# A change to a kernel

A Trainium2 kernel in raw Bass. Each change is traced through the code before it is run; then its result is given, and at the end why.

## The inputs

From the reference program:

~~~python
D_MODEL = 1024
BATCH = 1
SEQ = 256
DEPTH = 1
MEM_LEN = 256
HEAD_DIM = 64
N_HEADS = D_MODEL // HEAD_DIM
N_KV_GROUPS = 4
HEADS_PER_GROUP = N_HEADS // N_KV_GROUPS
CMP_BLOCK = 32
CMP_STRIDE = 16
SEL_BLOCK = 64
SEL_TOP_N = 16
WINDOW = 512
Q_BLOCK = 128
SEL_Q_CHUNK = 16
CONV_CH = D_MODEL
CONV_WIDTH = 31
X_HEADS = 4
X_HEAD_DIM = D_MODEL // X_HEADS
D_FF = int(math.ceil(8 * D_MODEL / 3 / 256)) * 256
REL_BUCKETS = 32
REL_MAX_DIST = 128
EPS = 1e-6
SPLIT_SIZES = (
    2 * CONV_CH,
    N_HEADS * HEAD_DIM,
    N_KV_GROUPS * HEAD_DIM,
    N_KV_GROUPS * HEAD_DIM,
    N_KV_GROUPS * HEAD_DIM,
    N_KV_GROUPS * HEAD_DIM,
    N_KV_GROUPS * HEAD_DIM,
    N_KV_GROUPS * HEAD_DIM,
    3 * N_HEADS,
    D_MODEL,
    D_MODEL,
)
N_IN = sum(SPLIT_SIZES)
SPLIT_POINTS = tuple(int(v) for v in np.cumsum(SPLIT_SIZES)[:-1])
D_MIX = D_MODEL
D_A = D_MIX // 2
D_B = D_MIX - D_A
A_GROUPS = 8
A_GROUP_DIM = D_A // A_GROUPS
CHUNK = 128
B_HEADS = 8
N_KEYS = 128
def setup_inputs(seed=0):
    out = dict(first_inputs(seed))
    for name, value in second_inputs(seed + 1).items():
        if name != "x":
            out[name + "_2"] = value
    return out
def setup_inputs(seed=0):
    import zlib
    import numpy as np
    out = dict(_drawn_inputs(seed))
    spreads = {}
    factors = {'norm_mix_g': 3.104,
     'conv_ln_g': 2.726,
     'norm_x_g': 6.649,
     'ln_v_g_2': 10.55,
     'ln_v_b_2': 9.861,
     'b_spatial_2': 10.412,
     'out_norm_a_g_2': 10.774,
     'out_norm_b_g_2': 10.305,
     'norm2_g_2': 9.936,
     'final_norm_g_2': 8.178,
     'conv_dw_b': 3.234,
     'conv_ln_b': 4.726,
     'norm_ffn_g': 4.305}
    for name, (base, spread) in spreads.items():
        noise = np.random.default_rng([zlib.crc32(name.encode()), seed]).standard_normal(out[name].shape)
        drawn = base * np.exp(spread * noise) if base else spread * noise
        out[name] = __import__('jax').numpy.asarray(drawn.astype(out[name].dtype))
    for name, factor in factors.items():
        out[name] = (out[name] * factor).astype(out[name].dtype)
    return out
~~~

## The kernel

This version passes the check below. Parts that the changes do not touch are left out, as marked.

~~~python
from contextlib import ExitStack
import math
import numpy as np
import concourse.bass as bass
from concourse import mybir
F32 = mybir.dt.float32
F32R = mybir.dt.float32r
U32 = mybir.dt.uint32
ALU = mybir.AluOpType
ACT = mybir.ActivationFunctionType
AX = mybir.AxisListType.X
# ... lines 12 to 18 stand in the diff
EPS = 1e-6
NEG = -1e30
MAX_FLOOR = -1e29
G, R, HD = 4, 4, 64
NH = G * R
CONV_W = 31
CMP_BLOCK, CMP_STRIDE = 32, 16
NCMP = (S - CMP_BLOCK) // CMP_STRIDE + 1
XH, XHD = 4, 256
FC = 22
H2, HD2 = 8, 64
PH, TOPK, NK = 8, 16, 128
NEXP = 128
EARLY = NEXP // 2
TB = 4
BLOCKS = S // TB
STAGES = [("xk", 8), ("xv", 8), ("kc", 2), ("vc", 2), ("uconv", 16), ("q", 8), ("ks", 2), ("kw", 2), ("gates", 1), ("v", 4),
          ("gattn", 8), ("gconv", 8), ("pwout", 16), ("xq", 8), ("xo", 8),
          ("ffn", 3 * FC), ("va", 4), ("q2", 4), ("k2", 4), ("ua", 4), ("v2", 4), ("wout2", 8),
          ("wq2", 2 * PH), ("expert_u", NEXP), ("expert_v", NEXP)]
FIRST, UNITS = {}, 0
HEADS_ALONE = (5, 10, 15)
GATE_UNITS = 16 - len(HEADS_ALONE)
PWOUT = [(0, 0), (0, 1), (0, 2), (1, 0), (0, 3), (1, 1), (0, 4), (1, 2), (0, 5), (1, 3), (0, 6), (1, 4), (0, 7), (1, 5), (1, 6), (1, 7)]
for _name, _n in STAGES:
    FIRST[_name] = UNITS
    UNITS += _n
(G_MIX, G_X, G_FFN, G_FINAL, G_NORM1, G_NORM2, CONV_B, CONV_LNG, CONV_LNB, G_OUT2, G_BOTH) = range(11)
def build(nc, stream, xT_d, memT_d, cols_d, dw_d, onehot_d, relb_d, pos_d, w1_d, w2_d, ident_d, iota_d,
          lnv_d, rope_d, wsT_d, bs_d, lc_d, skT_d, fg_d, out_d):
    ctx = ExitStack()
    with ctx:
        def sb(name, shape, dt=F32):
            return ctx.enter_context(nc.sbuf_tensor(name, shape, dt))
        def sem(name):
            return ctx.enter_context(nc.semaphore(name))
# ... lines 55 to 91 left out
        bias = at(17408, NH, 384)
# ... lines 93 to 100 left out
        cmid = at(32040, 2, G * NCMP)
        posterm = at(32160, 2)
        kcmp = at(32164, 2 * NCMP)
        gates = at(32194, 3, NH, TT)
# ... lines 105 to 109 left out
        onehot = at(6144, 512)
        relb = at(6656, NH)
        brow = at(6688, 512)
# ... lines 113 to 125 left out
        tmpA = at(18432, TT, 512)
        tmpB = at(19456, TT, 512)
        prob2 = at(20480, 2, 512)
        pT2 = at(21504, 8, 512)
        rinv8 = at(13480, 8, 2)
        qq = at(16384, 2 * PH, S)
        eq = at(16384, P, TOPK)
        prod = at(18432, PH, TOPK, TOPK)
        sc = at(20480, TT, 2 * PH, NK)
        cand = at(20480, TT * PH, TOPK, TOPK)
        rest = at(24576, 256)
        val = at(24832, TT, PH, 2, TOPK)
        idx = at(25344, TT, PH, 2, TOPK).bitcast(U32)
        idxf = at(25856, TT, PH, 2, TOPK)
        cval = at(26368, TT * PH, TOPK)
        cidx = at(26624, TT * PH, TOPK).bitcast(U32)
        cpart = at(26880, 2, TT * PH * TOPK).bitcast(U32)
        cpartf = at(27392, 2, TT * PH * TOPK)
        pick = at(27904, 3, TT, PH * TOPK)
        psm = at(28672, TT * PH)
        iota = at(28688, P)
        skT = at(28816, 2, P)
        iota_k = sb("iota_k", [P, P])
        wall = at(0, P, S)
        act_hot = act2[:].rearrange("p a (b i) -> p (a b) i", i=NEXP)
        std_hot = std[:].rearrange("p (b i) -> p b i", i=NEXP)
        row_hot = [[act_hot[:, j, :] for j in range(TB)], [std_hot[:, 0, :], std_hot[:, 1, :], ident[:], ones[:]]]
        fin = at(0, TT, D)
# ... lines 154 to 160 stand in the diff
        unit_done = sem("unit_done")
        bank_free = [sem(f"bank_free{b}") for b in range(8)]
        act_seq, dve_seq, pool_seq = sem("act_seq"), sem("dve_seq"), sem("pool_seq")
        consts_in, const2_in, lnv_in = sem("consts_in"), sem("const2_in"), sem("lnv_in")
        x_in, mem_in = sem("x_in"), [sem("mem_first"), sem("mem_second")]
        onehot_in = sem("onehot_in")
        w1_in = sem("w1_in")
        init = sem("init")
        norm_sq = sem("norm_sq")
        col_sum = sem("col_sum")
        col_std = sem("col_std")
        silu_done = sem("silu_done")
        ffn_prod = sem("ffn_prod")
        norm_sum = sem("norm_sum")
        norm_out = sem("norm_out")
        opnd_hi = sem("opnd_hi")
        opnd_ready = sem("opnd_ready")
        brow_done = sem("brow_done")
        brow_sb = sem("brow_sb")
        brow_out = sem("brow_out")
        bias_in = sem("bias_in")
        z_in = [sem("kc_shifted"), sem("vc_shifted")]
        gate_sig = sem("gate_sig")
        cmp_h = sem("cmp_h")
        cmp_o = sem("cmp_o")
        taps = sem("taps")
        scores = sem("scores")
        biased = sem("biased")
        exped = sem("exped")
        scale_ready = sem("scale_ready")
        scaled = sem("scaled")
        probsT = sem("probsT")
        attended = sem("attended")
        conv_sum = sem("conv_sum")
        conv_cent = sem("conv_cent")
        conv_sq = sem("conv_sq")
        csum_done = sem("csum_done")
        csum_seq = sem("csum_seq")
        y_split = sem("y_split")
        wout_bank = sem("wout_bank")
        conv_var = sem("conv_var")
        conv_ln = sem("conv_ln")
        conv_act = sem("conv_act")
        y_ready = sem("y_ready")
        xs = sem("xs")
        xs_max = sem("xs_max")
        xs_rinv = sem("xs_rinv")
        xs_scaled = sem("xs_scaled")
        xpt = sem("xpt")
        xo_done = sem("xo_done")
        xo_ready = sem("xo_ready")
        xo_bank = sem("xo_bank")
# ... lines 213 to 245 left out
        U = FIRST
# ... lines 247 to 255 left out
        def pwout_unit(kind, n):
            return U["pwout"] + PWOUT.index((kind, n))
# ... lines 258 to 262 left out
        def _(sp):
            def load(u, slot, guarded):
                if guarded:
                    sp.wait_ge(lo_ready, u - RING + 1)
                src = stream[u] if isinstance(u, int) else stream[bass.ds(u, 1)].rearrange("a p n -> p (a n)")
# ... lines 268 to 285 left out
        def _(pe):
# ... lines 287 to 303 left out
            def project_cols(u, b, name=None, first=None):
# ... lines 305 to 313 left out
                m.then_inc(unit_done, 1)
# ... lines 315 to 319 left out
            def row_unit(u0, j, b, first=None):
# ... lines 321 to 333 left out
                m.then_inc(unit_done, 1)
# ... lines 335 to 358 left out
            take(2, "brow")
            pe.matmul(bank[2][0:NH, :], relb[0:32], onehot[0:32], start=True, stop=True).then_inc(brow_done, 1)
            pe.wait_ge(init, 2)
            norm(N_MIX)
            project_rows(U["xv"], 0, "xv0")
            project_rows(U["xv"] + 4, 2, "xv1")
            for name in ("kc", "vc", "uconv", "q", "ks", "kw"):
# ... lines 366 to 372 left out
            for l in range(CMP_BLOCK // 2):
                for kv in range(2):
                    m = pe.matmul(bank[kv][kv * HD:(kv + 1) * HD, 0:(G + 1) * NCMP], w1[:, kv, l, :],
                                  z[kv][:, :, 2 * l:2 * l + CMP_STRIDE * (NCMP - 1) + 1:CMP_STRIDE],
# ... lines 377 to 381 left out
            pe.matmul(bank[2][:, 0:G * NCMP], w2[0:HD, 0, :], cmid[0:HD, 0, :], start=True, stop=True).then_inc(cmp_o, 1)
            drained(1)
            take(3, "vcmp")
            for g in range(G):
                m = pe.matmul(bank[3][0:NCMP, g * HD:(g + 1) * HD], cmid[HD:P, 1, g * NCMP:(g + 1) * NCMP], w2[HD:P, 1, 0:HD],
# ... lines 387 to 392 left out
            def nsa_scores(pair):
# ... lines 394 to 401 left out
                for t in range(TT):
                    for hh in (2 * pair, 2 * pair + 1):
                        c, r, g, gp = head(hh)
                        m = pe.matmul(bank[2 * (hh % 2)][:, 384 + t * NCMP:384 + (t + 1) * NCMP], qT[r, c, t * P:(t + 1) * P],
                                      kcmp[r, gp * NCMP:(gp + 1) * NCMP], start=True, stop=True)
                        if t == TT - 1:
                            m.then_inc(scores, 1)
            def nsa_transposes(hh):
                s = hh % 2
                pe.wait_ge(scaled, hh + 1)
                for b in range(2):
# ... lines 413 to 417 left out
                    m = pe.transpose(bank[4 + b][0:NCMP, 384:512], prob[:, s, 768 + b * NCMP:768 + (b + 1) * NCMP], ident[:])
                m.then_inc(probsT, 1)
            def nsa_values(pair):
# ... lines 421 to 434 left out
                for hh in both:
                    c, r, g, gp = head(hh)
                    pe.matmul(o[r, 0:S], vcmp[0:NCMP, gp, r], pT[0:NCMP, hh % 2, :, 384:512], start=False, stop=True,
# ... lines 438 to 441 left out
            for t in range(TT):
                t0 = slice(t * P, (t + 1) * P)
                take(4 + t, ("gates", t))
                for c in range(KC):
                    n0 = slice(c * P, c * P + 3 * NH)
                    o, s = bank[4 + t][:, 0:3 * NH], u % RING
# ... lines 448 to 450 left out
            m.then_inc(unit_done, 1)
# ... lines 452 to 456 left out
            for pair in range(NH // 2):
                nsa_transposes(2 * pair)
                if pair + 1 < NH // 2:
# ... lines 460 to 475 left out
            def rows_out(u, n, xh, xl, name, landed_bank):
# ... lines 477 to 486 left out
                m.then_inc(unit_done, 1)
            for kind, n in PWOUT:
                u = pwout_unit(kind, n)
                if kind == 0:
# ... lines 491 to 556 left out
            def ffn_up(u, slot, b, free, first=None):
# ... lines 558 to 566 left out
                m.then_inc(unit_done, 1)
            def ffn_down(u, slot, f, par, first=False, last=False):
# ... lines 569 to 576 left out
                m.then_inc(unit_done, 1)
# ... lines 578 to 714 left out
            def expert_up(u, slot, b, free, first=None):
# ... lines 716 to 723 left out
                m.then_inc(unit_done, 1)
# ... lines 725 to 759 left out
            def expert_down(u, slot, n, par, last=False):
# ... lines 761 to 763 left out
                    t0 = slice(t * P, (t + 1) * P)
                    for half in range(2):
                        n0 = slice(half * 512, (half + 1) * 512)
                        o = bank[2 * t + half][:, :]
                        pe.matmul(o, h_hi[:, par, t0], w_hi[:, slot, n0], start=False, stop=False, skip_group_check=True)
                        pe.matmul(o, h_hi[:, par, t0], w_lo[:, slot, n0], start=False, stop=False, skip_group_check=True)
                        m = pe.matmul(o, h_lo[:, par, t0], w_hi[:, slot, n0], start=False, stop=last, skip_group_check=True)
                    if last and t == 0:
                        m.then_inc(fin_bank, 1)
                m.then_inc(unit_done, 1)
            u0 = U["expert_v"]
            with pe.Fori(0, NEXP // RING - 1) as i:
                for k in range(RING):
                    expert_down(i * RING + (u0 + k), (u0 + k) % RING, i * RING + k, k % 2)
            for n in range(NEXP - RING, NEXP):
                expert_down(u0 + n, (u0 + n) % RING, n, n % 2, last=n == NEXP - 1)
        @block.gpsimd
        def _(pool):
            pool.wait_ge(mem_in[0], 16)
            pool.dma_start(xT, xT_d).then_inc(x_in, 16)
            pool.dma_start(onehot[0:32], onehot_d).then_inc(onehot_in, 16)
            pool.dma_start(relb[0:32], relb_d).then_inc(onehot_in, 16)
            pool.dma_start(cols[:, 0:10, :], cols_d).then_inc(consts_in, 16)
            pool.dma_start(ident[:], ident_d).then_inc(consts_in, 16)
            pool.dma_start(dw, dw_d).then_inc(consts_in, 16)
            pool.memset(ones[:], 1.0 / D).then_inc(init, 1)
            pool.memset(eps[:], EPS).then_inc(init, 1)
            pool.memset(vconv[:, :, 0:CONV_W - 1], 0.0).then_inc(init, 1)
            for kv in range(2):
# ... lines 793 to 807 stand in the diff
            pool.dma_start(w2[HD:P, 1, 0:HD], w2_d[1]).then_inc(w1_in, 16)
            for kv in range(2):
                pool.dma_start(z[kv][0:HD, G, 0:CMP_BLOCK], pos_d[kv]).then_inc(w1_in, 16)
                pool.dma_start(z[kv][HD:P, G, 0:CMP_BLOCK - 1], pos_d[kv][:, 1:CMP_BLOCK]).then_inc(w1_in, 16)
            for kv, (name, src) in enumerate((("kc", kcT), ("vc", vcT))):
                for j in range(2):
                    emptied(pool, (name, j))
                for odd in range(2):
# ... lines 816 to 823 stand in the diff
            for hh in range(NH):
                s = hh % 2
                pool.wait_ge(scale_ready, hh + 1)
                pool.wait_ge(exped, hh + 1)
                for b in range(3):
                    for t in range(TT):
                        n0, n1 = [(0, P), (P, 384)][t] if b < 2 else (t * NCMP, (t + 1) * NCMP)
# ... lines 831 to 836 stand in the diff
                        if pair == 0:
                            pool.tensor_tensor(csum, cacc[:, 0, :], cacc[:, 1, :], ALU.add).then_inc(csum_seq, 1)
                        else:
                            pool.wait_ge(csum_seq, 2 * pair - 1)
                            pool.tensor_tensor(csum, csum, cacc[:, 2 * pair, :], ALU.add).then_inc(csum_seq, 1)
                            pool.wait_ge(csum_seq, 2 * pair)
                            ins = pool.tensor_tensor(csum, csum, cacc[:, 2 * pair + 1, :], ALU.add)
                            ins.then_inc(csum_seq if pair < 3 else csum_done, 1)
            for h in range(XH):
                pool.wait_ge(xs_rinv, h + 1)
                emptied(pool, ("xs", h))
                for t in range(TT):
                    v = xprob[:, h % 2, t * S:(t + 1) * S]
                    ins = pool.tensor_scalar(v, v, rinv[:, h % 2, t:t + 1], 1.0, ALU.mult, ALU.mult)
                ins.then_inc(xs_scaled, 1)
            pool.wait_ge(norm_sum, 3)
            for dst, src in ((wsT, wsT_d), (rope, rope_d), (bs, bs_d), (lc, lc_d), (skT, skT_d), (iota, iota_d)):
                pool.dma_start(dst, src).then_inc(const2_in, 16)
            for n in range(2):
                pool.dma_start(lnv[:, n, :], lnv_d[n:n + 1, :].to_broadcast([P, 512])).then_inc(lnv_in, 16)
            for t in range(TT):
                emptied(pool, ("route", t))
            for n in range(BLOCKS):
                q = n % 2
                if n >= 2:
                    pool.wait_ge(wall_ps, n - 1)
                for j in range(TB):
                    token = slice(n * TB + j, n * TB + j + 1)
# ... lines 865 to 867 left out
            pool.dma_start(fg, fg_d.to_broadcast([P, D])).then_inc(fg_in, 16)
        @block.scalar
        def _(act):
            rounded, seq = [0], [0]
            def hi(u, slot):
                act.wait_ge(landed[slot], (u - slot) * (16 // RING) + 16)
                if not isinstance(u, int) or u >= RING:
                    act.wait_ge(unit_done, u - RING + 1)
                act.activation(w_hi[:, slot, :], raw[:, slot, :], ACT.Copy).then_inc(hi_ready, 1)
# ... lines 877 to 884 left out
            def from_unit(u):
                hi_to(u + RING)
                act.wait_ge(unit_done, u + 1)
            def copy_cols(name, n, dst, scale=1.0, func=ACT.Copy):
# ... lines 889 to 891 left out
            def copy_rows(name, first, dst, scale=1.0, func=ACT.Copy):
# ... lines 893 to 896 left out
            def norm(k, b=3):
                act.wait_ge(norm_sum, k + 1)
                act.activation(std[:], bank[b][:, 0:S], ACT.Sqrt, bias=eps[:, 0:1]).then_inc(bank_free[b], 1)
            def squares(c):
                act.activation(sq[:, c, :], xT[:, c, :], ACT.Square).then_inc(norm_sq, 1)
            def residual_squares(name):
                for j in range(KC):
                    hi_to(U[name] + j + RING)
                    emptied(act, (name, j))
                    squares(j)
            def scaled_operand(k, gain):
                operand(k, lambda c: xT[:, c, :], lambda c: None, scale=lambda c: cols[:, gain, c:c + 1])
            def operand(k, source, ready, first=0, scale=None):
                hi_to(FIRST_USE[k] + RING - 1)
                act.wait_ge(unit_done, FIRST_USE[k]) if FIRST_USE[k] else None
                for c in range(KC):
                    ready(c)
                    act.activation(a_hi[:, c, :], source(c), ACT.Copy, scale=1.0 if scale is None else scale(c))\
                       .then_inc(opnd_hi, 1)
            def normed_operand(k, n):
                operand(k, lambda c: hf[:, c, :], lambda c: act.wait_ge(norm_out, KC * n + c + 1))
            def row_std(v, n):
                act.wait_ge(stat_ready, n)
                act.activation(v, v, ACT.Sqrt, bias=eps[:, 0:1]).then_inc(stat_std, 1)
            for half in range(2):
                act.wait_ge(mem_in[half], 16)
                for c in range(half * KC // 2, (half + 1) * KC // 2):
                    act.activation(a_hi[:, c, :], hf[:, c, :], ACT.Copy).then_inc(opnd_hi, 1)
                hi_to(half + 1)
            hi_to(RING - 1)
            act.wait_ge(x_in, 16)
            act.activation(sq, xT, ACT.Square).then_inc(norm_sq, 1)
# ... lines 929 to 935 stand in the diff
                copy_rows(f"xv{half}", U["xv"] + 4 * half, [vx[:, t, half * 512:(half + 1) * 512] for t in range(TT)])
            act.wait_ge(consts_in, 48)
            normed_operand(O_MIX, 0)
            for name, dst in (("kc", kcT), ("vc", vcT)):
                for j in range(2):
                    copy_cols(name, j, dst[:, j, :])
            for j in range(KC):
                from_unit(U["uconv"] + 2 * j + 1)
                if j >= 2:
                    emptied(act, ("uconv", 2 * (j - 2)))
                b, _ = filled[("uconv", 2 * j + 1)]
                act.activation(act2[:, j % 2, :], bank[b][:, 0:S], ACT.Sigmoid).then_inc(bank_free[b], 1)
            for j in range(8):
                copy_cols("q", j, qT[:, j, :], scale=HD ** -0.5)
            for name, dst in (("ks", ksT), ("kw", kwT)):
                for j in range(2):
                    copy_cols(name, j, dst[:, j, :])
            for kv in range(2):
                act.wait_ge(cmp_h, kv + 1)
                r = slice(kv * HD, (kv + 1) * HD)
                after(act.activation(posterm[r, kv:kv + 1], bank[kv][r, G * NCMP:G * NCMP + 1], ACT.Copy))
                act.activation(cmid[r, kv, :], bank[kv][r, 0:G * NCMP], ACT.Silu, bias=posterm[r, kv:kv + 1])\
                   .then_inc(bank_free[kv], 1)
            act.wait_ge(cmp_o, 1)
            for odd in range(2):
                r = slice(odd * HD, (odd + 1) * HD)
                k4 = bank[2][r, 0:G * NCMP].rearrange("p (a o n) -> p a o n", a=2, o=2)[:, :, odd, :]
                ins = act.activation(kcmp[r, :].rearrange("p (a n) -> p a n", a=2), k4, ACT.Copy)
            ins.then_inc(bank_free[2], 1)
            act.wait_ge(cmp_o, 2)
            act.activation(vcmp[0:NCMP], bank[3][0:NCMP, 0:2 * P].rearrange("p (a b) -> p a b", a=2), ACT.Copy)\
               .then_inc(bank_free[3], 1)
            def nsa_exp(hh):
                s = hh % 2
                act.wait_ge(biased, hh + 1)
                for b in range(3):
                    for t in range(TT):
                        n0, n1 = [(0, P), (P, 384)][t] if b < 2 else (t * NCMP, (t + 1) * NCMP)
                        v = prob[:, s, 384 * b + n0:384 * b + n1]
                        k = 2 * b + t
                        ins = act.activation(v, v, ACT.Exp, bias=mx[:, s, k:k + 1], accum_out=sums[:, s, k:k + 1])
                ins.then_inc(exped, 1)
            from_unit(U["gates"])
            for t in range(TT):
                b, _ = filled[("gates", t)]
                act.activation(gates[:, :, :, t], bank[b][:, 0:3 * NH].rearrange("p (b h) -> p b h", b=3), ACT.Sigmoid)\
# ... lines 982 to 986 left out
            def gate_copy(n, b=7):
                act.wait_ge(unit_done, U["gattn"] + n + 1)
                dst = gatt[:, n, :] if n < KC else gcon[:, n - KC, :]
                act.activation(dst, bank[b][:, 0:S], ACT.Copy).then_inc(bank_free[b], 1)
            def probs_out(hh):
# ... lines 992 to 995 left out
                for b in range(2):
                    act.activation(pT[:, s, b, :], bank[4 + b][:, :], ACT.Copy).then_inc(bank_free[4 + b], 1)
            for pair in range(NH // 2):
# ... lines 999 to 1004 left out
                if pair + 1 < NH // 2:
# ... lines 1006 to 1008 left out
                if pair + 1 < NH // 2:
# ... lines 1010 to 1025 left out
            act.activation(std[:], bank[1][:, 0:S], ACT.Sqrt, bias=eps[:, 0:1]).then_inc(bank_free[1], 1)
            for c in range(KC):
                act.wait_ge(conv_ln, c + 1)
                act.activation(sq[:, c, :], hf[:, c, :], ACT.Silu, bias=cols[:, CONV_LNB, c:c + 1]).then_inc(conv_act, 1)
# ... lines 1030 to 1035 left out
            for i, (kind, n) in enumerate(PWOUT):
                hi_to(U["pwout"] + i + RING)
                if kind == 1 and n + 2 < KC or i == 1 or i == 2:
                    k = n + 2 if kind == 1 else i - 1
                    act.wait_ge(y_ready, k + 1)
                    if k >= 2:
                        act.wait_ge(unit_done, pwout_unit(1, k - 2) + 1)
                    act.activation(h_hi[:, k % 2, :], hf[:, k, :], ACT.Copy).then_inc(opnd_hi, 1)
            def tail_operand(name, k, gain, released):
                act.wait_ge(unit_done, FIRST_USE[k] - 1)
                for c in range(KC):
                    emptied(act, (name, c // 2))
                    if c == released:
                        act.wait_ge(unit_done, FIRST_USE[k])
                    act.activation(a_hi[:, c, :], xT[:, c, :], ACT.Copy, scale=cols[:, gain, c:c + 1]).then_inc(opnd_hi, 1)
# ... lines 1051 to 1053 left out
            def x_exp(h):
# ... lines 1055 to 1058 left out
                for t in range(TT):
                    ins = act.activation(xprob[:, s, t * S:(t + 1) * S], bank[6][:, t * S:(t + 1) * S], ACT.Exp,
                                         bias=mx[:, s, t:t + 1], accum_out=sums[:, s, t:t + 1])
                ins.then_inc(bank_free[6], 1)
            def x_copy(h):
# ... lines 1064 to 1066 left out
                act.activation(xpT[:, h % 2, :], bank[7][:, :], ACT.Copy).then_inc(bank_free[7], 1)
            def x_hi(h):
                for k in range(2):
# ... lines 1070 to 1072 left out
                    act.activation(dst[:, c, :], bank[(4 if h else 2) + k][:, 0:S], ACT.Copy).then_inc(opnd_hi, 1)
# ... lines 1074 to 1102 left out
            def ffn_hi(par, f):
                act.wait_ge(ffn_prod, f + 1)
                act.activation(h_hi[:, par, :], act2[:, par, :], ACT.Copy).then_inc(hid_hi, 1)
# ... lines 1106 to 1135 left out
            def copy_scaled(name, dst, col, func=ACT.Copy):
# ... lines 1137 to 1146 left out
            def rotated_copies(n):
                for half in range(2):
                    act.wait_ge(qk_t, 2 * n + half + 1)
                    act.activation(qk2T[:, n, 2 * half:2 * half + 2, :].rearrange("p a b -> p (a b)"), bank[6 + half][:, :],
                                   ACT.Copy).then_inc(bank_free[6 + half], 1)
# ... lines 1152 to 1154 left out
            def exp2(h):
                s = h % 2
                act.wait_ge(s2_biased, h + 1)
                for t in range(TT):
                    v = prob2[:, s, t * S:(t + 1) * S]
                    ins = act.activation(v, v, ACT.Exp, bias=mx[:, s, t:t + 1], accum_out=sums[:, s, t:t + 1])
                ins.then_inc(s2_exp, 1)
            def probs_copy(h):
                act.wait_ge(p2t, h + 1)
                act.activation(pT2[:, h, :], bank[5][:, :], ACT.Copy).then_inc(bank_free[5], 1)
            def mix_hi(half):
                for c in range(4 * half, 4 * half + 4):
                    act.wait_ge(mix_t, c + 1)
                    act.activation(a_hi[:, c, :], bank[c][:, 0:S], ACT.Copy, scale=cols[:, G_OUT2, c:c + 1]).then_inc(opnd_hi, 1)
# ... lines 1169 to 1189 left out
            def subkey_copy(hp):
                act.wait_ge(sk_s, hp + 1)
                b, _ = filled[("sk", hp)]
                act.activation(sc[:, :, hp, :], bank[b][:, 0:S].rearrange("p (t k) -> p t k", t=TT), ACT.Copy)\
                   .then_inc(bank_free[b], 1)
            for j in range(2 * PH):
                copy_cols("wq2", j, qq[:, j, :])
                if j == 1:
                    act.wait_ge(col_sum, 2)
                    act.activation(rcol, bank[6][:, 0:2 * TT:2], ACT.Sqrt, bias=eps[:, 0:1]).then_inc(bank_free[6], 1)
# ... lines 1200 to 1205 left out
            def early_gelu(i, k):
                u = u0 + k
                hi(i * RING + (u + 3), (u + 3) % RING)
                act.wait_ge(unit_done, i * RING + (u + 1))
                tile = wall[:, bass.ds(i * RING + k, 1), :].rearrange("p a t -> p (a t)")
# ... lines 1211 to 1217 left out
            for t in range(TT):
                act.wait_ge(route_t, t + 1)
                act.activation(routeT[:, :, t * P:(t + 1) * P], bank[6 + t][:, 0:384].rearrange("p (a b) -> p a b", a=3), ACT.Copy)\
# ... lines 1221 to 1226 left out
            def hidden_hi(n, par):
                act.activation(h_hi[:, par, :], wall[:, bass.ds(n, 1), :].rearrange("p a t -> p (a t)"), ACT.Copy)\
                   .then_inc(ehid_hi, 1)
            for n in range(BLOCKS):
# ... lines 1231 to 1237 left out
                act.wait_ge(unit_done, u0 + n + 1)
# ... lines 1239 to 1242 left out
            def down(i, k):
                n = i * RING + k
                act.wait_ge(unit_done, n + u0)
# ... lines 1246 to 1258 left out
            for n in range(NEXP - RING, NEXP - 1):
                act.wait_ge(unit_done, u0 + n)
# ... lines 1261 to 1270 left out
            def fin_std(t):
                act.wait_ge(stat_ready, TT + 3 + t)
                act.activation(rinv[:, 0, t:t + 1], rinv[:, 0, t:t + 1], ACT.Sqrt, bias=eps[:, 0:1], scale=1.0 / D).then_inc(stat_std, 1)
# ... lines 1274 to 1276 left out
            act.wait_ge(unit_done, UNITS)
# ... lines 1278 to 1280 left out
        def _(dve):
# ... lines 1282 to 1294 left out
            def from_unit(u):
                lo_to(u + RING)
                dve.wait_ge(unit_done, u + 1)
# ... lines 1298 to 1300 left out
            def normed(n, gain, dst):
                rstd(("norm", n))
                for c in range(KC):
                    dve.scalar_tensor_tensor(dst[:, c, :], xT[:, c, :], cols[:, gain, c:c + 1], std[:], ALU.mult, ALU.mult)\
                       .then_inc(norm_out, 1)
            def scaled_rest(k, gain):
                lo_to(FIRST_USE[k] + RING - 1)
                for c in range(KC):
                    dve.wait_ge(opnd_hi, KC * k + c + 1)
                    dve.scalar_tensor_tensor(a_lo[:, c, :], xT[:, c, :], cols[:, gain, c:c + 1], a_hi[:, c, :].bitcast(F32),
                                             ALU.mult, ALU.subtract).then_inc(opnd_ready, 1)
            def operand_rest(k, source):
                lo_to(FIRST_USE[k] + RING - 1)
                h0 = KC * k
                for c in range(KC):
                    dve.wait_ge(opnd_hi, h0 + c + 1)
                    dve.tensor_tensor(a_lo[:, c, :], source(c), a_hi[:, c, :].bitcast(F32), ALU.subtract)\
                       .then_inc(opnd_ready, 1)
            def residual(name):
                for j in range(KC):
                    from_unit(U[name] + j)
                    b, _ = filled[(name, j)]
                    dve.tensor_tensor(xT[:, j, :], bank[b][:, 0:S], xT[:, j, :], ALU.add).then_inc(bank_free[b], 1)
                for j in range(KC):
                    emptied(dve, (name, j))
            for half in range(2):
                for c in range(half * KC // 2, (half + 1) * KC // 2):
                    dve.wait_ge(opnd_hi, c + 1)
                    dve.tensor_tensor(a_lo[:, c, :], hf[:, c, :], a_hi[:, c, :].bitcast(F32), ALU.subtract).then_inc(opnd_ready, 1)
# ... lines 1330 to 1336 stand in the diff
            dve.scalar_tensor_tensor(mean2[:, :, 1], cols[:, G_FINAL, :], 1.0 / D, cols[:, G_FINAL, :], ALU.mult, ALU.mult)
            lo_to(U["xv"] + RING)
            normed(N_MIX, G_MIX, hf)
            operand_rest(O_MIX, lambda c: hf[:, c, :])
            dve.wait_ge(init, 3)
            dve.wait_ge(brow_out, 16)
            def glu(j):
                dve.wait_ge(unit_done, U["uconv"] + 2 * j + 2)
                emptied(dve, ("uconv", 2 * j + 1))
                b, _ = filled[("uconv", 2 * j)]
                dve.tensor_tensor(vconv[:, j, CONV_W - 1:], bank[b][:, 0:S], act2[:, j % 2, :], ALU.mult)\
                   .then_inc(bank_free[b], 1)
                emptied(dve, ("uconv", 2 * j))
            def tap(n):
                pair, k, c = n // (2 * CONV_W), n // 2 % CONV_W, n % 2
                c += 2 * pair
                v, w = vconv[:, c, k:k + S], dw[:, c, k:k + 1]
                if k == 0:
                    ins = dve.tensor_scalar(cacc[:, c, :], v, w, cols[:, CONV_B, c:c + 1], ALU.mult, ALU.add)
                else:
                    dve.wait_ge(taps, n - 1)
                    ins = dve.scalar_tensor_tensor(cacc[:, c, :], v, w, cacc[:, c, :], ALU.mult, ALU.add)
                ins.then_inc(taps, 1)
            tapped = [0]
            def some_taps(count):
                for n in range(tapped[0], min(tapped[0] + count, KC * CONV_W)):
                    tap(n)
                tapped[0] = min(tapped[0] + count, KC * CONV_W)
            for u in range(U["kc"], U["gates"]):
                lo_to(u + RING)
                j = u - U["uconv"] - 2
                if 0 <= j < 2 * KC and j % 2 == 0:
                    glu(j // 2)
                if u >= U["uconv"] + 4:
                    some_taps(3 if u < U["q"] else 4)
# ... lines 1372 to 1377 stand in the diff
                    return dve.tensor_tensor_reduce(out, scored, distances, 1.0, MAX_FLOOR, ALU.add, ALU.max, mx[:, s, n:n + 1])
                for b in (1, 0):
# ... lines 1380 to 1393 stand in the diff
                dve.tensor_scalar(mx[:, s, :], mx[:, s, :], -1.0, None, ALU.mult).then_inc(biased, 1)
            def nsa_scale(hh):
                s = hh % 2
                dve.wait_ge(exped, hh + 1)
                after(dve.tensor_scalar(rinv[:, s, :], sums[:, s, :], 1e-30, None, ALU.max))
                after(dve.reciprocal(rinv[:, s, :], rinv[:, s, :]))
                r3 = rinv[:, s, :].rearrange("p (b t) -> p b t", b=3)
                dve.tensor_tensor(r3, r3, gates[:, :, hh, :], ALU.mult).then_inc(scale_ready, 1)
            def nsa_out(c):
                dve.wait_ge(attended, 2 * c + 2)
                b, _ = filled[("o", c)]
                dve.tensor_copy(qT[:, c, :], bank[b][:, 0:S]).then_inc(bank_free[b], 1)
# ... lines 1406 to 1412 stand in the diff
            lo_to(U["v"] + RING)
            for t in range(TT):
                emptied(dve, ("gates", t))
            nsa_scale(0)
            some_taps(2)
            lo_to(U["v"] + 1 + RING)
            nsa_scale(1)
            for j in range(2, 4):
                some_taps(3)
                lo_to(U["v"] + j + RING)
            for pair in range(NH // 2):
                if pair + 1 < NH // 2:
                    nsa_bias(2 * pair + 2)
                    nsa_bias(2 * pair + 3)
                if gate_unit(2 * pair) is not None:
                    lo_to(U["gattn"] + gate_unit(2 * pair) + RING)
                if pair + 1 < NH // 2:
                    nsa_scale(2 * pair + 2)
                some_taps(6)
                if pair + 1 < NH // 2:
                    nsa_scale(2 * pair + 3)
                nsa_out(pair)
                if gate_unit(2 * pair + 1) is not None:
                    lo_to(U["gattn"] + gate_unit(2 * pair + 1) + RING)
                some_taps(6)
            some_taps(KC * CONV_W)
            dve.wait_ge(conv_sum, 1)
            dve.wait_ge(taps, KC * CONV_W)
# ... lines 1441 to 1454 left out
            def mixed_chunk(j):
                lo_to(pwout_unit(0, j) + RING)
                dve.wait_ge(unit_done, pwout_unit(0, j) + 1)
# ... lines 1458 to 1475 left out
            def add_bank(name, b, landed_bank, units):
                if b < 3:
                    dve.wait_ge(landed_bank, b + 1)
                else:
                    dve.wait_ge(unit_done, units)
# ... lines 1481 to 1554 left out
            def ffn_pre(u, par):
                dve.wait_ge(unit_done, u + 1)
                dve.tensor_tensor(act2[:, par, :], bank[4 + 2 * par][:, 0:S], std[:], ALU.mult)\
                   .then_inc(bank_free[4 + 2 * par], 1)
            def ffn_gate(u, par, f, n):
                dve.wait_ge(unit_done, u + 2)
# ... lines 1561 to 1624 left out
            def rotate(name, rows, t):
                emptied(dve, (name, t))
                x3 = rows[:, t, :].rearrange("p (a b) -> p a b", b=32)
                xh = rows[:, t, :].rearrange("p (h a b) -> p h a b", a=2, b=32)
                ca = tmpA[:, t, :].rearrange("p (h a b) -> p h a b", a=2, b=32)
                sa = tmpB[:, t, :].rearrange("p (h a b) -> p h a b", a=2, b=32)
                for k, dst in enumerate((tmpA, tmpB)):
                    ins = dve.tensor_tensor(dst[:, t, :].rearrange("p (a b) -> p a b", b=32), x3,
                                            rope[:, t, k, :].unsqueeze(1).to_broadcast([P, 16, 32]), ALU.mult)
# ... lines 1634 to 1640 left out
            for name, rows, beside in (("q2", q2, "k2"), ("k2", k2, "ua")):
                lo_to(U[beside] + RING)
                rotate(name, rows, 0)
                lo_to(U[beside] + 1 + RING)
                rotate(name, rows, 1)
# ... lines 1646 to 1751 left out
            for t in range(TT):
                after(dve.tensor_tensor(cand[:, t * PH:(t + 1) * PH, :, :], val[:, t, :, 0, :].unsqueeze(3).to_broadcast([P, PH, TOPK, TOPK]),
                                        val[:, t, :, 1, :].unsqueeze(2).to_broadcast([P, PH, TOPK, TOPK]), ALU.add))
# ... lines 1755 to 1757 left out
            dve.tensor_tensor(pick[:, 2, :, :].rearrange("p t (h k) -> p (t h) k", k=TOPK), cval,
                              cval[:, :, 0:1].to_broadcast([P, TT * PH, TOPK]), ALU.subtract).then_inc(c_sub, 1)
# ... lines 1760 to 1763 left out
            for t in range(TT):
                for k in range(2):
                    early_lo(2)
                    after(dve.tensor_tensor(eq, cpartf[:, k, t * P:(t + 1) * P].unsqueeze(2).to_broadcast([P, P, TOPK]),
                                            iota_k[:, 0:TOPK].unsqueeze(1).to_broadcast([P, P, TOPK]), ALU.is_equal))
                    early_lo(2)
                    after(dve.tensor_tensor(prod, eq.rearrange("p (h k) j -> p h k j", h=PH),
                                            idxf[:, t, :, k, :].unsqueeze(2).to_broadcast([P, PH, TOPK, TOPK]), ALU.mult))
# ... lines 1772 to 1777 left out
            for t in range(TT):
                w3 = pick[:, 2, t, :].rearrange("p (h k) -> p h k", k=TOPK)
                dve.tensor_tensor(w3, w3, psm[:, t * PH:(t + 1) * PH].unsqueeze(2).to_broadcast([P, PH, TOPK]), ALU.mult)\
# ... lines 1781 to 1805 left out
            def hidden_lo(n, par):
                dve.wait_ge(ehid_hi, n + 1)
                dve.tensor_tensor(h_lo[:, par, :], wall[:, bass.ds(n, 1), :].rearrange("p a t -> p (a t)"),
# ... lines 1809 to 1851 left out
def distance_buckets():
    n = np.arange(S)
    nf = np.maximum(n, 1).astype(np.float32)
    large = 16 + (np.log(nf / np.float32(16)) / np.float32(math.log(8)) * np.float32(16)).astype(np.int32)
    return np.where(n < 16, n, np.minimum(large, 31))
def kernel(**inputs):
# ... lines 1858 to 1861 left out
    feats = np.concatenate([np.arange(h * HD, (h + 1) * HD) for h in heads])
    w = a["w_in"][0]
    cut = np.cumsum([2 * D, NH * HD] + [G * HD] * 6 + [3 * NH, D, D])
    wu, wq, wkc, wvc, wks, wvs, wkw, wvw, wg, wgc, wga = np.split(w, cut[:-1], axis=1)
    glu = np.stack([wu[:, :D].reshape(D, KC, P), wu[:, D:].reshape(D, KC, P)], axis=2).reshape(D, 2 * D)
    wg = wg.reshape(D, 3, NH)[:, [1, 2, 0]][:, :, heads].reshape(D, 3 * NH)
    gates = np.concatenate([wg, np.zeros((D, P - 3 * NH), np.float32)], axis=1)
    xkv, fin, fout = a["xkv_w"][0], a["ffn_in_w"][0], a["ffn_out_w"][0]
    F = FC * P
    fa, fb, fd = c_units(fin[:, :F]), c_units(fin[:, F:]), fout.reshape(FC, P, D)
    ffn = [fa[0], fb[0]]
    for f in range(1, FC):
        ffn += [fa[f], fb[f], fd[f - 1]]
    ffn.append(fd[FC - 1])
    pw, wout = c_units(a["conv_pw_w"][0][:, feats]), a["w_out"][0][feats].reshape(KC, P, D)
    w2i = a["w_in_2"][0]
    eu = a["expert_u_2"][0].reshape(NEXP, P, KC, P).transpose(0, 3, 2, 1).reshape(NEXP, P, D)
    ev = a["expert_v_2"][0].reshape(NEXP, P, D)
    stream = np.concatenate([
        c_units(xkv[:, :D]), r_units(xkv[:, D:D + 512]), r_units(xkv[:, D + 512:]), c_units(wkc), c_units(wvc),
        c_units(glu), c_units(wq[:, feats]), c_units(wks), c_units(wkw), c_units(gates),
        r_units(np.concatenate([wvs, wvw], axis=1)), c_units(wga[:, feats]), c_units(wgc[:, feats]),
        np.stack([(pw, wout)[kind][n] for kind, n in PWOUT]), c_units(a["xq_w"][0]), a["xo_w"][0].reshape(KC, P, D),
        np.stack(ffn)] + [r_units(w2i[:, 512 * n:512 * (n + 1)]) for n in (1, 2, 3, 0, 4)] + [
        a["w_out_2"][0].reshape(KC, P, D), c_units(a["w_query_2"][0]), eu, ev])
    cols = np.stack([chunks(v)[:, :, 0] for v in (
        a["norm_mix_g"][0], a["norm_x_g"][0], a["norm_ffn_g"][0], a["final_norm_g"], a["norm1_g_2"][0], a["norm2_g_2"][0],
        a["conv_dw_b"][0], a["conv_ln_g"][0], a["conv_ln_b"][0],
# ... lines 1890 to 1896 stand in the diff
    inv = (1.0 / (np.float32(10000.0) ** (np.arange(0, HD2, 2, dtype=np.float32) / np.float32(HD2)))).astype(np.float32)
    ang = np.arange(S, dtype=np.float32)[:, None] * inv[None, :]
    rope = np.stack([np.cos(ang), np.sin(ang)], axis=1).astype(np.float32).reshape(TT, P, 2, 32).transpose(1, 0, 2, 3)
    host = {
        "stream": stream, "xT": chunks(a["x"][0].T), "memT": chunks(a["mem"][0].T), "cols": cols,
        "dw": chunks(a["conv_dw_w"][0].T), "onehot": onehot, "relb": a["rel_bias"][:, heads],
        "pos": a["cmp_pos"][0].transpose(0, 2, 1), "w1": a["cmp_w1"][0].reshape(2, CMP_BLOCK // 2, P, HD).transpose(0, 2, 1, 3).reshape(2, P, -1), "w2": a["cmp_w2"][0],
        "ident": np.eye(P, dtype=np.float32), "iota": np.tile(np.arange(P, dtype=np.float32), (P, 1)),
        "lnv": np.stack([a["ln_v_g_2"][0], a["ln_v_b_2"][0]]), "rope": rope,
        "wsT": a["w_spatial_2"][0].transpose(2, 0, 1), "bs": a["b_spatial_2"][0].T, "lc": lc,
        "skT": a["sub_keys_2"][0].transpose(2, 0, 1), "fg": a["final_norm_g_2"][None, :],
    }
    nc = bacc.Bacc("TRN2", target_bir_lowering=False, num_devices=1)
    args, arrays = [], {}
    for name, v in host.items():
        arrays[f"in_{name}"] = np.ascontiguousarray(v)
        args.append(nc.dram_tensor(f"in_{name}", v.shape, F32, kind="ExternalInput").ap())
    out = nc.dram_tensor("out_rows", (S, D), F32, kind="ExternalOutput").ap()
    build(nc, *args, out)
    r = run_bass_kernel_spmd(nc, [arrays], core_ids=[0])
    return r.results[0]["out_rows"].reshape(1, S, D)
~~~

## The check

Each version is built for the chip and then run in the instruction-level simulator with its race detector on. The run must end, and the outputs must be finite and agree with the reference within bounds. A version can fail by a data race, a semaphore race, a deadlock, NaN or inf, wrong values, a read of memory that it has not written, or a refusal by the build. The simulator fills memory that was never written with NaN and refuses most reads of bytes that still belong to an earlier tile.

## Change 1, to the kernel above

~~~diff
--- before.py
+++ after.py
@@ -12,7 +12,6 @@
 P = 128
 S = 256
 TT = S // P
-SHIFTS = 16
 D = 1024
 KC = D // P
 RING = 4
@@ -154,7 +153,7 @@
         fsq = at(2048, TT, D)
         fg = hot[:].rearrange("p q t i -> p (q t i)")
         bank = [ctx.enter_context(nc.psum_tensor(f"bank{b}", [P, 512], F32)) for b in range(8)]
-        bias_d = nc.dram_tensor("bias_rows", [NH, SHIFTS, 512], F32, kind="Internal")
+        bias_d = nc.dram_tensor("bias_rows", [NH, 512], F32, kind="Internal")
         landed = [sem(f"unit_landed{s}") for s in range(RING)]
         hi_ready = sem("hi_ready")
         lo_ready = sem("lo_ready")
@@ -793,15 +792,12 @@
                 pool.memset(z[kv][:, G, :], 0.0).then_inc(pool_seq, 1)
             emptied(pool, "brow")
             pool.wait_ge(brow_sb, 1)
-            pool.dma_start(bias_d.ap(), brow[0:NH].unsqueeze(1).to_broadcast([NH, SHIFTS, 512])).then_inc(brow_out, 16)
+            pool.dma_start(bias_d.ap(), brow[0:NH]).then_inc(brow_out, 16)
             pool.wait_ge(brow_out, 16)
-            def bias_rows(group, after_units):
-                pool.wait_ge(unit_done, after_units)
-                p0 = group * SHIFTS
-                rows = bass.AP(bias_d, P - 1 - p0, [[511, SHIFTS], [SHIFTS * 512, NH], [1, 384]])
-                pool.dma_start(bias[p0:p0 + SHIFTS, :, :], rows).then_inc(bias_in, 16)
-            for group in range(4):
-                bias_rows(group, U["xv"] + 1 + 3 * group)
+            def bias_rows(pair):
+                rows = bass.AP(bias_d, 2 * pair * 512 + 1, [[1, P], [512, 2], [1, 384]])
+                pool.dma_start(bias[:, 2 * pair:2 * pair + 2, :], rows).then_inc(bias_in, 16)
+            bias_rows(0)
             pool.wait_ge(pool_seq, 2)
             pool.dma_start(w2[0:HD, 0, 0:HD], w2_d[0]).then_inc(w1_in, 16)
             pool.dma_start(w2[0:HD, 0, HD:P], w2_d[0]).then_inc(w1_in, 16)
@@ -816,8 +812,7 @@
                     r = slice(odd * HD, (odd + 1) * HD)
                     pool.dma_start(z[kv][0:HD, odd:G:2, :], src[r, :, :]).then_inc(z_in[kv], 16)
                     pool.dma_start(z[kv][HD:P, odd:G:2, 0:S - 1], src[r, :, 1:S]).then_inc(z_in[kv], 16)
-            for group in range(4, P // SHIFTS):
-                bias_rows(group, U["uconv"] + 2 + 3 * (group - 4))
+            bias_rows(1)
             for kv in range(2):
                 pool.wait_ge(unit_done, U["uconv"] + 14 + 3 * kv)
                 pool.dma_start(w1[:, kv, :, :].rearrange("p a b -> p (a b)"), w1_d[kv]).then_inc(w1_in, 16)
@@ -831,6 +826,8 @@
                         v = prob[:, s, 384 * b + n0:384 * b + n1]
                         ins = pool.tensor_scalar(v, v, rinv[:, s, 2 * b + t:2 * b + t + 1], 1.0, ALU.mult, ALU.mult)
                 ins.then_inc(scaled, 1)
+                if s and hh // 2 + 2 < NH // 2:
+                    bias_rows(hh // 2 + 2)
                 for pair, after_head in enumerate((1, 2, 11, NH - 1)):
                     if hh == after_head:
                         pool.wait_ge(taps, 2 * CONV_W * (pair + 1))
@@ -929,7 +926,7 @@
             for j in range(8):
                 copy_cols("xk", j, kx[:, j, :])
             act.wait_ge(brow_done, 1)
-            act.activation(brow[0:NH, 0:S], bank[2][0:NH, 0:S], ACT.Copy).then_inc(bank_free[2], 1)
+            act.activation(brow[0:NH, S:2 * S], bank[2][0:NH, 0:S], ACT.Copy).then_inc(bank_free[2], 1)
             act.wait_ge(init, 2)
             norm(N_MIX)
             for half in range(2):
@@ -1330,7 +1327,7 @@
                 lo_to(half + 1)
             lo_to(RING - 1)
             dve.wait_ge(onehot_in, 32)
-            dve.memset(brow[0:NH, S:2 * S], NEG).then_inc(brow_sb, 1)
+            dve.memset(brow[0:NH, 0:S], NEG).then_inc(brow_sb, 1)
             dve.wait_ge(consts_in, 48)
             dve.tensor_tensor(cols[:, G_BOTH, :], cols[:, G_FINAL, :], cols[:, G_NORM1, :], ALU.mult)
             dve.memset(mean2[:, :, 0], 1.0 / D)
@@ -1372,6 +1369,7 @@
             def nsa_bias(hh):
                 s = hh % 2
                 dve.wait_ge(scores, hh + 1)
+                dve.wait_ge(bias_in, 16 * (hh // 2 + 1))
                 if hh >= 2:
                     dve.wait_ge(probsT, hh - 1)
                 def with_bias(out, scored, distances, n):
@@ -1380,14 +1378,14 @@
                     for t in range(TT):
                         n0, n1 = ((0, P), (P, 384))[t]
                         ins = with_bias(prob[:, s, 384 * b + n0:384 * b + n1], bank[2 * s + b][:, n0:n1],
-                                        bias[:, hh, P:S] if t == 0 else bias[:, hh, 0:S], 2 * b + t)
+                                        bias[:, hh, S - 1:P - 1:-1] if t == 0 else bias[:, hh, 383:P - 1:-1], 2 * b + t)
                     if b:
                         ins.then_inc(bank_free[2 * s + b], 1)
                 for t in range(TT):
                     j0 = CMP_BLOCK - 1 + P * (1 - t)
                     ins = with_bias(prob[:, s, 768 + t * NCMP:768 + (t + 1) * NCMP],
                                     bank[2 * s][:, 384 + t * NCMP:384 + (t + 1) * NCMP],
-                                    bias[:, hh, j0:j0 + CMP_STRIDE * (NCMP - 1) + 1:CMP_STRIDE], 4 + t)
+                                    bias[:, hh, 383 - j0::-CMP_STRIDE][:, 0:NCMP], 4 + t)
                 ins.then_inc(bank_free[2 * s], 1)
                 for b in (1, 0):
                     emptied(dve, ("s", b, hh))
@@ -1406,7 +1404,6 @@
             some_taps(22)
             lo_to(U["gates"] + RING)
             some_taps(16)
-            dve.wait_ge(bias_in, 16 * (P // SHIFTS))
             nsa_bias(0)
             nsa_bias(1)
             some_taps(18)
@@ -1890,7 +1887,7 @@
         np.concatenate([a["out_norm_a_g_2"][0], a["out_norm_b_g_2"][0]]))], axis=1)
     onehot = np.zeros((32, 512), np.float32)
     m = np.arange(S)
-    onehot[distance_buckets()[S - 1 - m], m] = 1.0
+    onehot[distance_buckets(), m] = 1.0
     q, k = np.arange(S)[:, None], np.arange(S)[None, :]
     seen = (np.abs(q - k) <= 64).astype(int) + ((q - k) % 4 == 0) + ((q - k) % 16 == 0)
     lc = np.where(seen > 0, np.log(np.maximum(seen, 1)), NEG).astype(np.float32).reshape(TT, P, S).transpose(1, 0, 2)
~~~

### Trace

1. The hunks in order.
 - `SHIFTS` is removed.
 - `bias_d` shrinks from [16, 16, 512] to [16, 512].
 - The pool store of `brow` loses its broadcast. `bias_rows(group, after_units)` becomes `bias_rows(pair)`, which loads all 128 partitions of two heads, and its `unit_done` waits go. `bias_rows(0)` is issued here.
 - After the z loads, `bias_rows(1)` replaces groups 4 to 7.
 - In the pool head loop, odd `hh` issues `bias_rows(hh // 2 + 2)` for pairs 2 to 7.
 - The scalar copy of bank 2 goes to `brow[.., S:2*S]`, and the vector memset of NEG goes to `brow[.., 0:S]`.
 - `nsa_bias` gains `wait_ge(bias_in, 16 * (hh // 2 + 1))` and reads `bias` backwards. The one wait for 128 is removed.
 - The host's `onehot` is ordered by distance.

2. Values: does the reversed table give the same biases? `brow` is now NEG at 0..255 and the bias of distance m at 256+m. The load begins at `2 * pair * 512 + 1` with steps [1,128],[512,2],[1,384], so partition p, column j holds brow[1+p+j]. The largest index is 1+127+383 = 511, inside one row. The last pair begins at 7168+1 and ends at 7168+512+511 = 8191, the last word of 16*512.
 For t=0, distance p-n needs column 255-n, and `S - 1:P - 1:-1` gives 255..128, 128 columns. For t=1, distance p+128-n needs 383-n, and `383:P - 1:-1` gives 383..128, 256 columns. Both match.

3. Compressed scores: NCMP = 224/16+1 = 15. The old column j meant distance p+128-j; the new column 383-j means the same. At t=0, j0 = 159 and the start is 224, so stepping -16 gives 224..0, exactly 15. At t=1, j0 = 31 and the start is 352, giving 352..0, 23 entries, cut to 15 (352..128). Shapes and values agree. As operands these are SBUF reads with a negative free step; the Trainium skill lists step -1 as normal for the Vector engine's modes and describes a backwards read on VectorE (the SBUF page). Whether the slicing accepts an open end with a negative step is not printed; the code relies on ordinary Python slice form.

4. `brow` producers: the scalar engine fills columns 256..511 and the vector engine columns 0..255, disjoint halves. The pool waits `emptied(pool, "brow")` and `brow_sb` 1 before the store. Bank 2 columns 0..255 come from `relb` and `onehot[.., 0:256]`, one nonzero per column by `onehot[distance_buckets(), m] = 1.0`. All 512 words per row are written before they are stored.

5. The DRAM round trip: the store increments `brow_out`, then `pool.wait_ge(brow_out, 16)` stands before the definition and the first load. All later loads follow on the same queue, so read-after-write on `bias_d` is closed by that wait. Repeated source addresses across partitions are only reads, and destination elements are each named once.

6. The removed `unit_done` waits: did they also protect the bytes at 17408..23551? The old group 0 waited for `U["xv"] + 1` = 9. The neighbouring allocations for that phase are in omitted lines 55 to 91 and 93 to 100. The step of three units per group looks like pacing, but the printed lines do not settle whether an earlier tenant exists.

7. Can the head loop deadlock? Pair 2 is loaded after the pool scales head 1. The vector engine asks for 48 in `nsa_bias(4)`, at loop pair 1, after `nsa_scale(1)` and after `nsa_out(0)`, which needs `attended` 2 and so both heads scaled. Pair 7 is loaded at hh=11, before the pool's taps wait for 186 at that same head, and is needed in `nsa_bias(14)`, after `nsa_out(5)`. That output needs head 11 scaled. Every load is issued in time, and 8 loads give 128 in all.

8. Does `bias_in` ≥ 16 prove that pair 0 landed? The writers are successive DMAs from the pool, each `.then_inc(bias_in, 16)`. Between `bias_rows(0)` and `bias_rows(1)` the pool starts w2, pos and z DMAs and waits on `pool_seq` and the drains of `kc` and `vc`. None of those depends on pair 0's load. No `bias_in` wait stands on the pool. So loads 0 and 1 may be in flight together.

9. Is there a queue order that would close this? The DMA page of the Trainium skill says that completion counts are per SDMA engine, and warns that two DMAs in flight on one semaphore can fill each other's count. Eight increments from load 0 and eight from load 1 reach 16 while half of load 0 is still missing. Taken alone, the wait in `nsa_bias(0)` then passes on either mixture. The single queue gives issue order, not completion order, so the suspicion stands.

10. The middle trips repeat it. `nsa_bias(2)` wants 32, while `bias_rows(2)` may start as soon as the pool has scaled head 1; that requires `exped` 2 and hence, of the `bias_in` waits, only the earlier wait of 16. By the `bias_in` waits alone, load 2's increments could therefore help meet 32 while load 1 is open. At the last trip, wait 128 covers all increments and is unambiguous. The old code used only that total wait. Nearby code gives `mem_in` two separate semaphores for its two partial waits, and `z_in` one per stream.

11. Does another wait hide it in practice? Much work lies between the early load and `nsa_bias(0)`, so timing probably delivers correct bytes. The `scores` and `probsT` waits concern TensorE work. Timing makes values likely right in a run but is no ordering for a race detector.

12. Weighing: table contents, index reversal, operand extents and progress hold. An old tenant of the bias bytes is open but unshown. The likely fault is a threshold wait on `bias_in` shared by loads that nothing orders; taken alone, the first one, 16 in `nsa_bias(0)`, could be met by load 1's increments. By the `bias_in` waits alone, the same gap leaves the bias read unordered with its load, but the ambiguous wait is the more direct finding. The forecast is a semaphore race.

Verdict before the run: it fails with a semaphore race (chance of passing: 8 in 100).

### Result

The version failed with a semaphore race.

~~~text
SemaphoreRace: DVE (I-9238) waits for semaphore $139 bias_in >= 48, which can be met by Pool (I-6141) (incremented it to 48) and also by Pool (I-6165) (incremented it to 64): on hardware the wait may pass after either.
~~~

## Trying a fix

Step 10 found it. The message's DVE wait, 48, is the one in `nsa_bias(4)` or `nsa_bias(5)`. I-6141, to 48, is `bias_rows(2)`, issued after head 1; I-6165, to 64, is `bias_rows(3)`, issued after head 3. Nothing orders the second after either.

~~~diff
--- before.py
+++ after.py
@@ -796,4 +796,6 @@
             pool.wait_ge(brow_out, 16)
             def bias_rows(pair):
+                if pair:
+                    pool.wait_ge(bias_in, 16 * pair)
                 rows = bass.AP(bias_d, 2 * pair * 512 + 1, [[1, P], [512, 2], [1, 384]])
                 pool.dma_start(bias[:, 2 * pair:2 * pair + 2, :], rows).then_inc(bias_in, 16)
~~~

Each load now starts only after all earlier loads have counted in full, so every increment that a `bias_in` wait leaves out comes after those it counted. The pool's own waits are exact, since no later load is issued yet. They need only loads already issued, so no deadlock arises. The risk left is a second fault: an earlier tenant of the `bias` bytes, or the backward slices. Chance of passing: 85 in 100.

The patched version passed the check.

The patched version passed, so the race is gone for the checker; it was not run on a chip. The patch cures the fault: `pool.wait_ge(bias_in, 16 * pair)` holds each load until all earlier ones have counted in full. It gives up the overlap of neighbouring loads, and the Pool engine's later work waits too. A semaphore for each pair would also mend it, without those waits on the Pool engine; that was not run.

## Why change 1 failed

For a wait for at least a count, an increment that it did not count is safe if it is ordered after the wait or after the increments that the wait counted; here the increment to 64 was ordered after neither. The DMA page of the Trainium skill gives the reason: partial increments of two DMAs in flight can add up to the threshold before the first has landed. The old kernel waited once, for the full total, before any bias use.

By the DMA page a chip could also read bias rows that have not landed; not run.

The trace in hindsight. The forecast of a semaphore race was right. Step 10 decides it: its argument, carried one trip further, is the race that the message reports. Steps 8, 9 and 12 centred on the wait for 16, whereas the message names 48 against 64; step 10 worked through 32 but did not write out 48. The waits for 16 and 32 come earlier in the run and were not reported; the TensorE waits ahead of the scores stand in left-out lines. Step 6 rested on left-out lines. The patched version keeps the removed `unit_done` waits removed and the reversed slices, so its pass closes the doubts of steps 3 and 6 for the checker, not for a chip.

To carry over. When one total wait on DMA loads is split into partial waits, check for each threshold whether a later load on that semaphore can be issued before the wait has passed. If it can, order that load after the wait or after the increments that the wait counts, or give it a semaphore of its own.
